# A change to a kernel

A Trainium2 kernel in raw Bass. Each change is traced through the code before it is run; then its result is given, and at the end why.

## The inputs

From the reference program:

~~~python
D_MODEL = 1024
BATCH = 1
SEQ = 512
DEPTH = 1
CTX_LEN = 256
GRID_W = 64
N_MIXERS = 2
EPS = 1e-6
N_MOD = 6
HG_EXPAND = 128
HG_HEADS = D_MODEL // HG_EXPAND
HG_DV = D_MODEL // HG_HEADS
HG_CHUNK = 64
N_HG_PROJ = 5
POOL_WINDOWS = (2, 4, 8, 16)
POOL_GROUPS = len(POOL_WINDOWS)
POOL_GDIM = D_MODEL // POOL_GROUPS
N_EXPERTS = 16
N_EXPERT_GROUPS = 4
EXPERTS_PER_GROUP = N_EXPERTS // N_EXPERT_GROUPS
TOP_K = 2
D_EXPERT = 256
DEPTH_2 = 2
CHUNK = 64
N_CONV_LAYERS = (DEPTH_2 + 1) // 2
N_GDN_LAYERS = DEPTH_2 // 2
CONV_WIDTH = 3
GDN_HEADS = 8
GDN_HEAD_DIM = D_MODEL // GDN_HEADS
GDN_QK_DIM = GDN_HEADS * GDN_HEAD_DIM
GDN_V_DIM = GDN_HEADS * GDN_HEAD_DIM
GDN_CONV_WIDTH = 4
GDN_IN_DIM = 2 * GDN_QK_DIM + 2 * GDN_V_DIM + 2 * GDN_HEADS
N_GROUPS = 8
EXPERTS_PER_GROUP_2 = 8
N_EXPERTS_2 = N_GROUPS * EXPERTS_PER_GROUP_2
D_EXPERT_2 = D_MODEL // 4
D_SHARED = D_MODEL // 2
MOE_BLOCK = 128
NORM_EPS = 1e-6
_drawn_inputs = setup_inputs
def setup_inputs(seed=0):
    out = dict(first_inputs(seed))
    for name, value in second_inputs(seed + 1).items():
        if name != "x":
            out[name + "_2"] = value
    return out
def setup_inputs(seed=0):
    import zlib
    import numpy as np
    out = dict(_drawn_inputs(seed))
    spreads = {}
    factors = {'ctx': 27.267,
     'c_ctx': 6.793,
     'hg_lb_bwd': 2.975,
     'gdn_norm_w_2': 14.11,
     'moe_group_b_2': 5.052,
     'moe_expert_b_2': 5.57,
     'hg_lb_fwd': 4.157}
    for name, (base, spread) in spreads.items():
        noise = np.random.default_rng([zlib.crc32(name.encode()), seed]).standard_normal(out[name].shape)
        drawn = base * np.exp(spread * noise) if base else spread * noise
        out[name] = __import__('jax').numpy.asarray(drawn.astype(out[name].dtype))
    for name, factor in factors.items():
        out[name] = (out[name] * factor).astype(out[name].dtype)
    return out
~~~

## The kernel

This version passes the check below. Parts that the changes do not touch are left out, as marked.

~~~python
F = 1024
NTOK = 512
NCTX = 256
EPS = 1e-6
class Dry:
    def __getattr__(self, name):
        return lambda *a, **k: self
    def __enter__(self):
        return self
    def __exit__(self, *a):
        return False
    def __gt__(self, other):
        return self
class Line:
# ... lines 15 to 18 left out
    def mark(self, *label):
        self.n += 1
        if label:
            self.marks[label] = (self.sem, self.n)
        return self.sem, 1
# ... lines 24 to 27 left out
    def wait_ge(self, *marks):
        for m in marks:
            if m is not None and m[1] > self.passed.get(m[0], 0):
                self.e.wait_ge(m[0], m[1])
                self.passed[m[0]] = m[1]
    def skip(self, before):
        if before:
            self.e.wait_ge(self.sem, before)
        if self.n > before:
            self.e.sem_inc(self.sem, self.n - before)
class Arrive:
# ... lines 39 to 45 left out
    def skip(self, e, before):
        if before:
            e.wait_ge(self.sem, 16 * before)
        if self.n > before:
            e.sem_inc(self.sem, 16 * (self.n - before))
class Turn:
    def __init__(self, which, held):
        self.which, self.held, self.n = list(which), held, 0
    def take(self, done):
        i = self.which[self.n % len(self.which)]
        self.n += 1
        before, self.held[i] = self.held.get(i), done
        return i, before
def program(nc, I, out):
# ... lines 60 to 71 left out
    def sb(name, shape, dt=f32):
        return ctx.enter_context(nc.sbuf_tensor(name, shape, dt))
    def sem(name):
        return ctx.enter_context(nc.semaphore(name))
# ... lines 76 to 82 stand in the diff
                pass
    ring = sb("ring", [128, RINGN * 2048])
    ar = sb("arena", [128, 32256])
    ident, ones, triS, b64 = (sb(n, [128, 128]) for n in ("ident", "ones", "triS", "b64"))
    trib, onesb = (sb(n, [128, 128], bf16) for n in ("trib", "onesb"))
    mf = sb("mf", [128, 128])
    mfi, mbi = sb("mfi", [128, 128], i32), sb("mbi", [128, 128], i32)
    mbc, mbsc, idc = (sb(n, [128, 64]) for n in ("mbc", "mbsc", "idc"))
    levc = [sb(f"lev{n}", [128, 64]) for n in (8, 16, 32, 64)]
    smask = sb("smask", [128, 768])
# ... lines 93 to 99 left out
    sc = sb("sc", [128, 24])
# ... lines 101 to 103 left out
    small = sb("small", [128, 256])
    lbc = sb("lbc", [128, 80])
    vec = sb("vec", [128, 432])
    PS = ctx.enter_context(nc.psum_tensor("PS", [128, 8, 512], f32))
    def view(off, *shape):
        n = 1
        for s in shape:
            n *= s
        v = ar[:, off:off + n]
        if len(shape) == 1:
            return v
        names = "abcd"[:len(shape)]
        return v.rearrange(f"p ({' '.join(names)}) -> p {' '.join(names)}", **dict(zip(names, shape)))
    def part(off):
        return second[AR0 + off][:, :].rearrange("p (k n) -> p k n", k=8)
    def bc(a, *shape):
        return a.to_broadcast([a.shape[0], *shape])
    marks, bank_of, slot_of, pair_of = {}, {}, {}, {}
    state = {}
    P, V, A, G = (Line(n, sem(n + "_done"), marks) for n in ("pe", "ve", "ac", "gp"))
    S = Line("sp", None, marks)
# ... lines 125 to 130 left out
    d_over = [[sem(f"d_over{j}_{i}") for i in range(n)] for j, n in enumerate((7, 8, 8))]
    def at(*label):
        m = marks.get(label)
        if m is None and not state["dry"]:
            raise KeyError(label)
        return m
# ... lines 137 to 146 left out
    def banks(*which):
        return Turn(which, state["banks"])
    def slots(*which):
# ... lines 150 to 152 left out
    def bank(*label):
        return PS[:, bank_of.get(label, 0), :]
    def take(turn, *label, done=None):
        bank_of[label], before = turn.take(done or ("ev", *label))
        if before:
            P.wait_ge(at(*before))
        return PS[:, bank_of[label], :]
    def mm(o, l, r, st, sp):
        return P.e.matmul(o, l, r, start=st, stop=sp)
    def mm3(o, l, r, st, sp):
        mm(o, l[0], r[0], st, False)
        mm(o, l[1], r[0], False, False)
        return mm(o, l[0], r[1], False, sp)
    def tr(o, i):
        return P.e.transpose(o, i, ident[:, :])
    def act(o, i, f, *label, **kw):
        A.wait_ge(A.here())
        A.e.activation(o, i, f, **kw).then_inc(*A.mark(*label))
    def tables():
        A.e.preload_act_table_set("natural_log_exp_and_others")
    def tt(o, a, b, op, *label):
        V.wait_ge(V.here())
        V.e.tensor_tensor(o, a, b, op).then_inc(*V.mark(*label))
# ... lines 176 to 181 left out
    def stt(o, a, s, b, op0, op1, *label):
        V.wait_ge(V.here())
        V.e.scalar_tensor_tensor(o, a, s, b, op0, op1).then_inc(*V.mark(*label))
    def red(o, a, op, *label):
        V.wait_ge(V.here())
        V.e.tensor_reduce(o, a, AX, op).then_inc(*V.mark(*label))
    def cp(o, a, *label):
        V.wait_ge(V.here())
        V.e.tensor_copy(o, a).then_inc(*V.mark(*label))
# ... lines 191 to 193 left out
    def gtt(o, a, b, op, *label):
        G.wait_ge(G.here())
        G.e.tensor_tensor(o, a, b, op).then_inc(*G.mark(*label))
    def gcp(o, a, *label):
        G.wait_ge(G.here())
        G.e.tensor_copy(o, a).then_inc(*G.mark(*label))
    def fill(o, v, *label):
        G.wait_ge(G.here())
        G.e.memset(o, v).then_inc(*G.mark(*label))
    def sel(o, i, pattern, base, cm, *label, op=ALU.is_ge, fillv=0.0):
        G.wait_ge(G.here())
        G.e.affine_select(out=o, in_=i, pattern=pattern, compare_op=op, fill=fillv,
                          base=base, channel_multiplier=cm).then_inc(*G.mark(*label))
    EXTRA = {8: 14336, 9: 4096, 10: 6144, 11: 29768}
    def unit(*label, k=8):
        s = slot_of.get(label, 0)
        a = ring[:, s * 2048:(s + 1) * 2048] if s < RINGN else view(EXTRA[s], 2048)
        return a.rearrange("p (k n) -> p k n", k=k)
    def load(turn, src, k, done, *label):
        slot_of[label], before = turn.take(done)
        if before:
            S.wait_ge(at(*before))
        S.e.dma_start(unit(*label, k=k), src).then_inc(*state["ring"][slot_of[label]].next("ld", *label))
    def cols_of(w, c0):
        return w[:, c0:c0 + 256].rearrange("(k p) n -> p k n", p=128)
# ... lines 219 to 223 left out
    def high(done, *label):
        pair_of[label], before = state["pairs"]["turn"].take(done)
        A.wait_ge(at("ld", *label), at(*before) if before else None)
        act(pair(*label)[0], unit(*label), ACT.Copy, "hi", *label)
    def low(*label):
        hi, lo = pair(*label)
        V.wait_ge(at("ld", *label), at("hi", *label))
# ... lines 231 to 234 left out
    crep = [view(15104 + 256 * i, 8, 32) for i in range(2)]
# ... lines 236 to 239 left out
    BM, N1, N2, LF, LB, CC = 0, 48, 56, 64, 80, 96
# ... lines 241 to 249 left out
    colA, colB, colC, colD = (cols[:, j * 128:(j + 1) * 128] for j in range(4))
    ROWV, PLACE, ROWS = {}, {}, []
    place = 0
    for name, src in (("gnorm", I["hg_gnorm"][0]), ("rb", I["router_b"]),
                      ("gb0", I["moe_group_b_2"][0]), ("eb0", I["moe_expert_b_2"][0]),
                      ("gb1", I["moe_group_b_2"][1]), ("eb1", I["moe_expert_b_2"][1]),
                      ("alog", I["gdn_a_log_2"][0]), ("dt", I["gdn_dt_bias_2"][0])):
        n = src.shape[0]
        ROWV[name] = vec[:, place:place + n]
        PLACE[name] = place
# ... lines 260 to 266 stand in the diff
    ABS1 = small[:, 0:48]
    hT = view(0, 8, 768)
    nd, la, lbm, lt = (lbc[:, 16 * i:16 * i + 16] for i in range(4))
    y_ds = {ne: nc.dram_tensor(f"y_d{ne}", ((ne + nov) * c_, F), f32, kind="Internal").ap()
            for ne, c_, nov in ((16, 128, 7), (64, 32, 32))}
    xn_d = nc.dram_tensor("xn_d", (NTOK, F), f32, kind="Internal").ap()
# ... lines 273 to 278 stand in the diff
        sel(v, ones[:, :].rearrange("p (j b) -> p j b", b=b), [[-b, 128 // b], [0, b]], 0, 1)
        sel(v, v, [[b, 128 // b], [0, b]], b - 1, -1)
    def consts_gp():
        fill(ident[:, :], 0.0)
# ... lines 283 to 287 left out
        gcp(trib[:, :], triS[:, :])
        gcp(onesb[:, :], ones[:, :])
        blockmask(b64, 64)
# ... lines 291 to 298 stand in the diff
            gtt(lev[i], lev[i], lev[i - 1], ALU.subtract)
        for o, m in zip((mbc, mbsc, idc, *levc), (mb, mbs, ident, *lev)):
# ... lines 301 to 307 stand in the diff
        G.wait_ge(G.here())
        G.e.iota(ioti[:, 0:4], pattern=[[128, 4]], base=1, channel_multiplier=1).then_inc(*G.mark())
        gcp(tok1[:, :], ioti[:, 0:4])
        G.wait_ge(G.here())
        G.e.tensor_scalar(tile128[:, :], tok1[:, :], tok1[:, 0:1], None, ALU.subtract).then_inc(*G.mark())
        G.wait_ge(G.here())
# ... lines 314 to 347 stand in the diff
    def first_sp():
        S.e.dma_start(xc, I["ctx"][0].rearrange("(t p) d -> p t d", p=128)).then_inc(*D("xc").next("ld", "xc"))
        S.e.dma_start(xl, I["x"][0].rearrange("(t p) d -> p t d", p=128)).then_inc(*D("xl").next("ld", "xl"))
        S.wait_ge(at("stage0"))
        for j, r, src in STAGED:
            S.e.dma_start(stage[r:r + src.shape[0], j, :], src).then_inc(*D("stage").next("ld", "stage"))
        turn = slots(*range(8))
        for n in range(8):
            mod_sp(n, turn)
# ... lines 357 to 373 stand in the diff
            for t in range(2):
                tr(b[:, t * 128:(t + 1) * 128], xc[:, t, k * 128:(k + 1) * 128])
# ... lines 376 to 378 left out
    def first_ve():
# ... lines 380 to 384 left out
        cp(crep[0][:, :, 0:2], sc[:, 0:16].rearrange("p (v k) -> p k v", k=8))
        cp(crep[1][:, :, 0], sc[:, 16:24], "crep")
        V.wait_ge(at("rs"))
# ... lines 388 to 395 stand in the diff
        for k in range(8):
            V.wait_ge(at("ps", "h", k))
            ts(hT[:, k, 0:256], bank("hc", k)[:, 0:256], ABS1[:, k:k + 1], ABS1[:, 8 + k:9 + k], ALU.mult, ALU.add, "ev", "hc", k)
    def first_ac():
# ... lines 400 to 403 left out
        A.wait_ge(at("ld", "xc"), at("ld", "xl"), at("eps"))
# ... lines 405 to 410 left out
        for k in range(8):
            A.wait_ge(at("ps", "h", k))
            act(hT[:, k, 256:768], bank("hl", k), ACT.Identity, "ev", "hl", k, scale=ABS1[:, 16 + k:17 + k], bias=ABS1[:, 24 + k:25 + k])
    v = view(6144, 6, F)
    sg = view(12288, 4, F)
# ... lines 416 to 421 stand in the diff
        turn = slots(0, 1)
        turn.n = 1
        load2(turn, cols_of(w_in, F), "v", 0)
# ... lines 425 to 428 left out
    def value_pe():
        P.end("first")
        meet(P, "first")
        turn = state["all"]
        for u in range(4):
            hi, lo = pair("v", u)
            P.wait_ge(at("hi", "v", u), at("lo", "v", u))
            for p in range(3):
                b = take(turn, "v", u, p)
                for t in (2 * p, 2 * p + 1):
                    c = slice(t * 128, (t + 1) * 128)
                    for k in range(8):
                        P.wait_ge(at("h2", k))
# ... lines 442 to 451 stand in the diff
            tt(nd[:, 8 * d:8 * d + 8], colA[:, c0 + 8:c0 + 16], colA[:, c0:c0 + 8], ALU.subtract, "nd")
        ts(la, nd, 0.0, None, ALU.max, None)
# ... lines 454 to 459 left out
        V.wait_ge(at("ld", "rows"))
# ... lines 461 to 464 left out
        for u in range(4):
            if u < 3:
                low("v", u + 1)
            for p in range(3):
                V.wait_ge(at("ps", "v", u, p))
# ... lines 470 to 480 stand in the diff
        act(lt, lt, ACT.Exp, scale=-1.0)
        act(lt, lt, ACT.Ln, "lt", bias=ones[:, 0:1])
        A.end("first")
        meet(A, "first")
        for k in range(8):
            act(h2[0][:, k, :], hT[:, k, :], ACT.Copy, "h2hi", k)
        for u in range(4):
            if u < 3:
# ... lines 489 to 495 stand in the diff
        meet(G, "first")
        fill(zrow, 0.0, "zrow")
        G.wait_ge(at("zrow"))
        for ne, c_, p in ((16, 128, 128), (64, 32, 128)):
# ... lines 500 to 527 stand in the diff
    def half_sp(key, h, done):
        c0 = {"q": 0, 0: 2 * F, 1: 3 * F}[key] + 128 * h
        S.wait_ge(at(*done))
        S.e.dma_start(hraw[key], w_in[:, c0:c0 + 128].rearrange("(k p) n -> p k n", p=128)).then_inc(*D(f"z{key}" if key != "q" else "zq").next("ld", "h", key, h))
    def ahead_sp(it):
# ... lines 533 to 546 stand in the diff
        for it in range(16):
            if it == 15:
                state["slots"].update({s_: ("ps", "z", 15) for s_ in (1, 2, 3)})
# ... lines 550 to 554 left out
    def lat_pe(bank_, slot, *label):
        hi, lo = h2p[slot]
        for k in range(8):
            P.wait_ge(at("hg2hi", k), at("hg2lo", k))
            i = mm3(bank_, (hi[:, k, :], lo[:, k, :]), (hg2[0][:, k, :], hg2[1][:, k, :]), k == 0, k == 7)
        i.then_inc(*P.mark("ps", *label))
    def proj_pe(it):
        h, d = it // 2, it % 2
        b = take(state["zl"], "zl", it)
        P.wait_ge(at("hi", "h", it), at("lo", "h", it))
# ... lines 565 to 572 stand in the diff
            b = take(state["q"], "q", h)
            P.wait_ge(at("hi", "hq", h), at("lo", "hq", h))
            lat_pe(b, 7, "q", h)
        yield
    def body_pe(it):
        h, d = it // 2, it % 2
        i_ = it % 2
        hc = slice(128 * h, 128 * h + 128)
        turn = state["body"]
        ba, bb = take(turn, "kda", it), take(turn, "kdb", it)
        P.wait_ge(at("ve", it), at("ge", it))
        for t in range(6):
# ... lines 585 to 621 stand in the diff
            pass
        mods_pe((12, 13))
        for it in range(16):
            B = body_pe(it)
# ... lines 626 to 632 stand in the diff
            next(Z, None)
            next(B)
# ... lines 635 to 640 left out
            next(B)
    def split_ac(key, it, slot):
# ... lines 643 to 652 stand in the diff
        if it % 2 == 0:
            split_ac("q", it, 7)
    def elem_ac(it):
        h, d = it // 2, it % 2
        c, i = 8 * d + h, it % 2
        if it:
            A.wait_ge(at("ve", it - 1), at("ge", it - 1))
# ... lines 660 to 663 left out
        A.wait_ge(at("ps", "zl", it))
# ... lines 665 to 670 left out
        act(T[1], T[1], ACT.Exp, scale=-1.0)
# ... lines 672 to 675 left out
        act(T[1], T[1], ACT.Exp, scale=-1.0)
        act(T[1], T[1], ACT.Ln, "l2", it, bias=ones[:, 0:1])
        A.wait_ge(at("t3", it))
# ... lines 679 to 691 stand in the diff
        yield
# ... lines 693 to 704 stand in the diff
        if d == 0:
            A.wait_ge(at("ps", "o", it), at("zero"))
            act(og[:, :, hc], bank("o", it).rearrange("p (t c) -> p t c", c=128), ACT.Copy, "ev", "o", it)
# ... lines 708 to 715 left out
        for _ in elem_ac(0):
# ... lines 717 to 720 left out
        for it in range(16):
# ... lines 722 to 746 left out
    def split_ve(key, it, slot):
        h = it // 2
        label = ("hq", h) if key == "q" else ("h", it)
        V.wait_ge(at("ld", "h", key, h), at("hi", *label))
        hi, lo = h2p[slot]
# ... lines 752 to 756 left out
    def elem_ve(it):
        h, d = it // 2, it % 2
        c, i = 8 * d + h, it % 2
        V.wait_ge(at("ev", "zl", it))
# ... lines 761 to 764 left out
        V.wait_ge(at("ge", it - 1) if it else at("zz"))
# ... lines 766 to 769 left out
        V.wait_ge(at("l2", it))
        tt(T[4], T[4], T[1], ALU.add)
# ... lines 772 to 785 stand in the diff
    def body_ve(it):
        h, d = it // 2, it % 2
# ... lines 788 to 798 stand in the diff
        if it:
# ... lines 800 to 818 stand in the diff
        if d == 1:
            V.wait_ge(at("ps", "o", it), at("ev", "o", it - 1))
            tt(og[:, :, hc], og[:, :, hc], bank("o", it).rearrange("p (t c) -> p t c", c=128), ALU.add, "ev", "o", it)
# ... lines 822 to 829 stand in the diff
        for _ in elem_ve(0):
            pass
        splits_ve(2)
        mods_ve((12, 13))
        for it in range(16):
            B = body_ve(it)
# ... lines 836 to 842 stand in the diff
            mods_ve(ms[0:1])
            next(B)
# ... lines 845 to 856 left out
    def elem_gp(it):
        h, d = it // 2, it % 2
        i = it % 2
        yield
# ... lines 861 to 878 stand in the diff
                pass
    def transposed2_pe(src, name, turn, *before):
        P.wait_ge(*before)
# ... lines 882 to 886 left out
    def transposed2_ve(dst, name, ab_=None, full=None):
# ... lines 888 to 896 left out
    def transposed2_ac(dst, name, ab_=None, full=None):
# ... lines 898 to 905 left out
    def row_gp(col, diag, name, *before):
        G.wait_ge(*before)
        gtt(diag.rearrange("p (k j) -> p k j", j=128), bc(ident[:, :].unsqueeze(1), 8, 128), bc(col.unsqueeze(2), 8, 128), ALU.mult, "diag", name)
    def row_pe(diag, name, turn):
        for n in range(2):
            b = take(turn, name, n)
            P.wait_ge(at("diag", name))
            mm(b, ones[:, :], diag[:, n * 512:(n + 1) * 512], True, True).then_inc(*P.mark("ps", name, n))
# ... lines 914 to 917 left out
    def gated_pe(a, name, u, turn, made):
        hi, lo = pair(name, u)
        P.wait_ge(at("hi", name, u), at("lo", name, u))
# ... lines 921 to 939 left out
    def gate_sp():
        turn = slots(0, 1)
# ... lines 942 to 945 left out
        S.e.dma_start(x, I["x"][0].rearrange("(t p) d -> p t d", p=128)).then_inc(*D("x").next("ld", "x"))
        turn = slots(2, 3, 0)
        for s_ in (2, 3):
# ... lines 949 to 951 left out
    def turn_gated_pe(u, turn):
        P.wait_ge(at("gated", u))
        for k in (2 * u, 2 * u + 1):
            b = take(turn, "oT", k)
            for t in range(4):
                i = tr(b[:, t * 128:(t + 1) * 128], og[:, t, k * 128:(k + 1) * 128])
            i.then_inc(*P.mark("ps", "oT", k))
    def gate_pe():
# ... lines 960 to 965 stand in the diff
            if u:
                turn_gated_pe(u - 1, turn)
# ... lines 968 to 976 left out
    def gate_ve():
# ... lines 978 to 997 left out
        V.wait_ge(at("ld", "x"), at("ev", "g1row", 1))
# ... lines 999 to 1029 left out
    def gate_gp():
# ... lines 1031 to 1038 left out
        for i, a in enumerate(abm):
            G.e.dma_start(a.rearrange("p (s k) -> p s k", k=8), ab_d[i].rearrange("s (p k) -> p s k", p=128),
                          allow_slow_non_contiguous=True).then_inc(*D("abp").next("ld", "abp"))
# ... lines 1042 to 1254 left out
        turn = state["units"]
# ... lines 1256 to 1260 left out
    def gate_up_pe(m, n):
        turn = state["units"]
        b2 = take(turn, "gu", m.i, n, 0), take(turn, "gu", m.i, n, 1)
        P.wait_ge(at("ev", "ta", m.i, n), at("ev", "tb", m.i, n))
        for w, b in enumerate(b2):
            P.wait_ge(*(at("ld", "m", m.i, n, w, h) for h in range(m.G_)))
# ... lines 1267 to 1277 left out
    def down_pe(m, n):
        turn = state["units"]
        b2 = take(turn, "down", m.i, n, 0), take(turn, "down", m.i, n, 1)
        P.wait_ge(at("ev", "hid", m.i, n), *(at("ld", "m", m.i, n, 2, h) for h in range(m.G_)))
# ... lines 1282 to 1287 left out
    def shared_pe(m):
        turn = state["side"]
        for p in range(2):
            for f in range(2):
                for w in range(2):
                    b, u = take(turn, "sh", m.i, p, f, w), unit("sh", m.i, p, w)
                    P.wait_ge(at("ld", "sh", m.i, p, w))
                    for k in range(8):
                        P.wait_ge(at("h2", m.i, k))
# ... lines 1297 to 1301 left out
        for t in range(4):
            for n in range(2):
                b = take(turn, "sd", m.i, t, n)
                P.wait_ge(at("ld", "sd", m.i, 0), at("ld", "sd", m.i, 1), at("ev", "sh", m.i, 1, 1, 1))
# ... lines 1306 to 1316 left out
    def prep_ve(m, step):
        if step == 0:
            V.wait_ge(at("ld", "abp"))
# ... lines 1320 to 1346 left out
    def tokens_pe(m, name, n0, n1):
        b = take(state["units"], name, m.i, done=({"tok": "idx", "tok2": "idx2"}[name], m.i))
        o = b[0:m.R, 0:n1 - n0]
        op3, _, obp, obt = one_hots(m, n1 - n0)
# ... lines 1351 to 1355 left out
    def moe_pe(m):
        some, state["units"], state["side"] = banks(*range(7)), banks(*range(6)), banks(6, 7)
        take(banks(7), "L", m.i)
        for t in range(4):
            b2 = take(some, "h2T", m.i, t, 0), take(some, "h2T", m.i, t, 1)
            P.wait_ge(at("xn", m.before, t))
# ... lines 1362 to 1372 left out
        for _ in range(m.gap - 1):
# ... lines 1374 to 1393 left out
        for _ in more:
# ... lines 1395 to 1432 left out
        for _ in range(n):
# ... lines 1434 to 1452 left out
        hi = m.hh.bitcast(i32)
# ... lines 1454 to 1460 left out
    def unit_hots(m, n0, n1, *label):
        n = n1 - n0
        _, oba, obp, obt = one_hots(m, n)
# ... lines 1464 to 1477 left out
    def route_ve(m):
# ... lines 1479 to 1501 left out
        V.e.tensor_tensor(four(m.elm), four(m.el), bc(m.ohg.unsqueeze(3), 4, NE // eg, eg), ALU.mult).then_inc(*V.mark())
# ... lines 1503 to 1527 left out
    def gates_of_ve(m, step):
        if m.i == 0:
            if step == 1:
                cand = RTX[:, 1024:1024 + 128].rearrange("p (t n e) -> p t n e", n=2, e=16)
                V.wait_ge(V.here())
                V.e.tensor_tensor(cand, m.oh.rearrange("p (t n) e -> p t n e", n=2), bc(m.L.unsqueeze(2), 4, 2, 16), ALU.mult).then_inc(*V.mark())
# ... lines 1534 to 1551 left out
    def more_places_ve(m, step):
        NE, NTH, NOV = m.NE, m.NTH, m.NOV
        if step == 0:
# ... lines 1555 to 1561 left out
            V.e.tensor_tensor_scan(m.ove, ones[:, 0:NE], m.nov, 0.0, ALU.mult, ALU.add).then_inc(*V.mark())
# ... lines 1563 to 1600 left out
        for _ in range(m.gap):
# ... lines 1602 to 1618 left out
        for _ in more:
# ... lines 1620 to 1666 left out
    def moe_ac(m):
        for t in range(4):
            A.wait_ge(at("xn", m.before, t))
            A.e.dma_start(xn_d[128 * t:128 * t + 128, :], XN[:, t, :]).then_inc(*D(f"xn_d{m.i}").next("xn_d", m.i))
            h2T_ac(m, t)
        A.wait_ge(at("ld", "abp"))
# ... lines 1673 to 1684 left out
        for _ in range(m.gap):
# ... lines 1686 to 1731 left out
    def moe_gp(m):
# ... lines 1733 to 1736 left out
        for n in range(m.NS):
            gather_gp(m, n)
            if n == 3:
                G.wait_ge(at("sq2", m.before, 3))
# ... lines 1741 to 1767 left out
        turn = slots(0, 1, 2, 3)
# ... lines 1769 to 1773 left out
    def conv_pe():
        turn = state["all"]
        transposed2_pe(XN, "c0", turn, at("xn", "m0", 3))
        for n, (p, s) in enumerate(TODO):
            wp = pair("cv", n)
            P.wait_ge(at("hi", "cv", n), at("lo", "cv", n))
            b2 = take(turn, "cv", n, 0), take(turn, "cv", n, 1)
            for f, b in enumerate(b2):
                c = slice(f * 128, (f + 1) * 128)
                for k in range(8):
                    P.wait_ge(at("hi", "c0", k), at("lo", "c0", k))
# ... lines 1785 to 1823 left out
    def conv_ac():
# ... lines 1825 to 1828 left out
        for n in weights_of(CVS, lambda w: high(last_of(w), *w)):
# ... lines 1830 to 1832 left out
            for f in range(2):
                ft = 2 * p + f
                if s == 1:
                    A.wait_ge(at("ps", "cv", n, f), at("ev", "cv", n - 2, f) if p else at("lo", "c0", 7))
# ... lines 1837 to 1898 left out
    def gates_first_pe():
        turn = state["all"]
# ... lines 1901 to 1905 left out
        P.wait_ge(at("ld", "wba"), at("wba0"))
# ... lines 1907 to 1911 left out
    def gates_pe():
        turn = state["all"]
# ... lines 1914 to 1916 left out
        tr(b[:, 0:128], baT).then_inc(*P.mark("ps", "bat"))
# ... lines 1918 to 1922 left out
        for x_, (m, src) in enumerate(((mf, gg), (b64, gg), (ident, beta))):
# ... lines 1924 to 1965 left out
    def gates_first_ac():
        A.wait_ge(at("x", "m1", 3))
# ... lines 1968 to 1977 left out
        act(g1, g1, ACT.Exp, scale=-1.0)
# ... lines 1979 to 1991 left out
        for _ in range(12):
# ... lines 1993 to 1995 left out
        for _ in range(8):
            next(N, None)
            next(U)
        for _ in N:
# ... lines 2000 to 2009 left out
        for _ in U:
            pass
    def heads_sp():
        for j, (s, h) in enumerate(GW):
            S.wait_ge(at("lo", "gw", j - 2) if j > 1 else at(*state["slots"][0]))
            c0 = F * s + 128 * h
            S.e.dma_start(graw[j % 2], wi[:, c0:c0 + 128].rearrange("(k p) n -> p k n", p=128)).then_inc(*D(f"z{j % 2}").next("ld", "gw", j))
    def units_pe():
        for j in range(32):
            hi, lo = gparts[j % 2]
            b = take(state["pre"], "pre", j)
            P.wait_ge(at("hi", "gw", j), at("lo", "gw", j))
            for k in range(8):
                P.wait_ge(at("hi", "hG", k), at("lo", "hG", k))
# ... lines 2024 to 2028 left out
    def norm_pe(i):
        for g in range(2):
            b = take(state["norm"], "bc", g, i)
            P.wait_ge(at("xp", g, i))
            mm(b, ones[:, :], XP, True, True).then_inc(*P.mark("ps", "bc", g, i))
# ... lines 2034 to 2036 left out
        for m in range(4):
            b = take(state["norm"], "nr", m, i)
            P.wait_ge(at("rr", m, i))
            mm(b, ones[:, :], RR, True, True).then_inc(*P.mark("ps", "nr", m, i))
# ... lines 2041 to 2051 left out
    def rows_of(name, i, s):
        T = Ts[i % 2]
# ... lines 2054 to 2059 left out
    def sol_pe(i):
        turn, T = state["sol"], Ts[i % 2]
        bk2, bq = take(turn, "kk", i), take(turn, "qk", i)
        P.wait_ge(*(at("made", m, i) for m in range(4)))
        for b, s, label in ((bk2, 1, "kk"), (bq, 0, "qk")):
# ... lines 2065 to 2129 left out
    def low_unit(j):
        hi, lo = gparts[j % 2]
        V.wait_ge(at("ld", "gw", j), at("hi", "gw", j))
        tt(lo, graw[j % 2], hi.bitcast(f32), ALU.subtract, "lo", "gw", j)
    def units_ve():
        def tap(j, i):
            s, h = GW[j]
            if s < 3:
                w, dst, b = 3 - i, tile_of(j), bank("pre", j)
# ... lines 2139 to 2221 left out
    def high_unit(j):
        A.wait_ge(at("ld", "gw", j), at("ps", "pre", j - 2) if j > 1 else at(*state["before gdn"][j]))
# ... lines 2224 to 2245 left out
    def norm_ac(i):
        T = Ts[i % 2]
# ... lines 2248 to 2288 left out
    def norm_gp(i):
        T = Ts[i % 2]
# ... lines 2291 to 2328 left out
    def out_pe(u, p):
        hi, lo = pair("go", u)
# ... lines 2331 to 2366 left out
        turn = state["all"] = banks(4, 5, 6, 7, 0, 1, 2, 3)
# ... lines 2368 to 2483 left out
        turn = slots(3, 0)
# ... lines 2485 to 2555 left out
    for engine in (sync, tensor, vector, scalar, gpsimd):
# ... lines 2557 to 2586 left out
~~~

## The check

Each version is built for the chip and then run in the instruction-level simulator with its race detector on. The run must end, and the outputs must be finite and agree with the reference within bounds. A version can fail by a data race, a semaphore race, a deadlock, NaN or inf, wrong values, a read of memory that it has not written, or a refusal by the build. The simulator fills memory that was never written with NaN and refuses most reads of bytes that still belong to an earlier tile.

## Change 1, to the kernel above

~~~diff
--- before.py
+++ after.py
@@ -76,7 +76,7 @@
     RINGN = 8
     second = {}
     AR0 = RINGN * 2048
-    for at_, n in ((2048, 2 * 2048), (2 * 2048, 2 * 2048), (4 * 2048, 4 * 2048), *((AR0 + o, 4096) for o in (6144, 8192, 12288, 16384, 18432, 20480, 27136)),
+    for at_, n in ((2048, 2 * 2048), (6 * 2048 + 1024, 1024), (AR0 + 30976, 1024), (2 * 2048, 2 * 2048), (4 * 2048, 4 * 2048), *((AR0 + o, 4096) for o in (6144, 8192, 12288, 16384, 18432, 20480, 27136)),
                    *((AR0 + o, 6144) for o in (0, 17408, 23552))):
         with nc.sbuf_tensor(f"before{at_}", [128, at_], f32):
             with nc.sbuf_tensor(f"second{at_}", [128, n], f32r) as second[at_]:
@@ -260,7 +260,6 @@
         ROWS.append((ROWV[name], src))
         place += n
     mrows = [view(15616 + 256 * i, 256) for i in range(2)]
-    mtmp = view(16128, 4)
     m1 = mod1[:, :].rearrange("p (f v) -> p f v", v=2)
     m2 = [mod2[:, 48 * i:48 * i + 48] for i in range(2)]
     rs = small[:, 64:80]
@@ -273,6 +272,7 @@
     x_d = nc.dram_tensor("x_d", (NTOK, F), f32, kind="Internal").ap()
     ALL = range(8)
     mb, mbs, *lev = (view(256 + 128 * i, 128) for i in range(6))
+    mfull = view(1280, 128)
     ioti = view(0, 128).bitcast(i32)
     def blockmask(o, b):
         v = o[:, :].rearrange("p (j b) -> p j b", b=b)
@@ -291,8 +291,9 @@
         sel(mf[:, :], b64[:, :], [[1, 128]], 0, -1)
         sel(mb[:, :], b64[:, :], [[-1, 128]], 0, 1)
         sel(mbs[:, :], b64[:, :], [[-1, 128]], -1, 1)
-        gcp(mfi[:, :], mf[:, :])
-        gcp(mbi[:, :], mb[:, :])
+        for mi, way in ((mfi, 1), (mbi, -1)):
+            sel(mfull, ones[:, :], [[way, 128]], 0, -way)
+            gcp(mi[:, :], mfull)
         for m, b in zip(lev, (8, 16, 32, 64)):
             blockmask(m, b)
         for i in (3, 2, 1):
@@ -301,7 +302,7 @@
             for half in (slice(0, 64), slice(64, 128)):
                 gcp(o[half, :], m[half, half])
         fill(smask[:, :], 1.0)
-        fill(smask[:, :].rearrange("p (n c) -> p n c", c=64)[:, :, 0:1], 0.0)
+        fill(smask[:, :].rearrange("p (n c) -> p n c", c=128)[:, :, 0:1], 0.0)
         G.wait_ge(G.here())
         G.e.iota(ioti, pattern=[[1, 128]], base=0, channel_multiplier=0).then_inc(*G.mark())
         gcp(iota[:, :], ioti)
@@ -314,34 +315,37 @@
         G.e.tensor_scalar(thr[:, 0:16], iota[:, 1:17], 32.0, None, ALU.mult).then_inc(*G.mark())
         G.wait_ge(G.here())
         G.e.tensor_scalar(thr[:, 16:24], iota[:, 1:9], 128.0, None, ALU.mult).then_inc(*G.mark("consts"))
-    MODS = [(I["w_mod"][0], u, 0, 2, colA[:, BM:BM + 48], m1) for u in range(24)]
-    MODS += [(I["ada_w_2"][i], u, 1, 1, colB[:, 48 * i:48 * i + 48], m2[i].unsqueeze(2)) for i in range(2) for u in range(24)]
+    MODS = [(I["w_mod"][0], 0, 2, colA[:, BM:BM + 48], m1)]
+    MODS += [(I["ada_w_2"][i], 1, 1, colB[:, 48 * i:48 * i + 48], m2[i].unsqueeze(2)) for i in range(2)]
     def mod_sp(n, turn):
-        load(turn, cols_of(MODS[n][0], 256 * MODS[n][1]), 8, ("ps", "mod", n), "mod", n)
-    def mod_pe(n, turn):
-        which = MODS[n][2]
-        w = unit("mod", n)
-        b = take(turn, "mod", n)
-        P.wait_ge(at("ld", "mod", n), at("crep"))
-        for half in range(2):
+        c, r = 1024 * (n % 24 // 4), 256 * (n % 4)
+        load(turn, MODS[n // 24][0][r:r + 256, c:c + 1024].rearrange("(k p) n -> p k n", p=128), 2, ("ps", "mod", n), "mod", n)
+    def mod_pe(n):
+        which = MODS[n // 24][1]
+        w, g, r = unit("mod", n, k=2), n // 4, n % 4
+        b = PS[:, 3, 0:256]
+        P.wait_ge(at("ld", "mod", n), at("crep"), at("ev", "mod", g - 1) if r == 0 and g else None)
+        for k in range(2):
             for j in range(4):
-                i = mm(b[32 * j:32 * j + 32, 0:256], crep[which][:, 4 * half + j, :], w[:, 4 * half + j, :], half == 0, half == 1)
+                i = mm(b[32 * j:32 * j + 32, :], crep[which][:, 2 * r + k, :], w[:, k, 256 * j:256 * j + 256], r == 0 and k == 0, r == 3 and k == 1)
         i.then_inc(*P.mark("ps", "mod", n))
-    def mod_turn_pe(n, turn):
-        b = take(turn, "modt", n)
-        P.wait_ge(at("ev", "mod", n))
+    def mod_turn_pe(g, turn):
+        b = take(turn, "modt", g)
+        P.wait_ge(at("ev", "mod", g))
         for f in range(2):
-            i = tr(b[:, f * 128:(f + 1) * 128], mrows[n % 2][:, f * 128:(f + 1) * 128])
-        i.then_inc(*P.mark("ps", "modt", n))
+            i = tr(b[:, f * 128:(f + 1) * 128], mrows[g % 2][:, f * 128:(f + 1) * 128])
+        i.then_inc(*P.mark("ps", "modt", g))
     def mod_ac(n):
-        A.wait_ge(at("ps", "mod", n), at("ps", "modt", n - 2) if n > 1 else None)
-        act(mrows[n % 2], bank("mod", n)[:, 0:256], ACT.Copy, "ev", "mod", n)
-    def mod_ve(n):
-        _, u, _, nv, bias, dest = MODS[n]
-        t3 = mtmp[:, 0:2 * nv].rearrange("p (f v) -> p f v", v=nv)
-        V.wait_ge(at("ps", "modt", n))
-        red(t3, bank("modt", n)[:, 0:256].rearrange("p (f j v) -> p f v j", j=4, v=32)[:, :, 0:nv, :], ALU.add, "ev", "modt", n)
-        tt(dest[:, 2 * u:2 * u + 2, :], t3, bc(bias[:, 2 * u:2 * u + 2].unsqueeze(2), 2, nv), ALU.add, "mod", n)
+        g = n // 4
+        if n % 4 == 3:
+            A.wait_ge(at("ps", "mod", n), at("ps", "modt", g - 2) if g > 1 else None)
+            act(mrows[g % 2], PS[:, 3, 0:256], ACT.Copy, "ev", "mod", g)
+    def mod_ve(g):
+        _, _, nv, bias, dest = MODS[g // 6]
+        c = slice(8 * (g % 6), 8 * (g % 6) + 8)
+        V.wait_ge(at("ps", "modt", g))
+        tt(dest[:, c, :].rearrange("p (j f) v -> p f j v", f=2), bank("modt", g)[:, 0:256].rearrange("p (f j v) -> p f j v", j=4, v=32)[:, :, :, 0:nv],
+           bc(bias[:, c].rearrange("p (j f) -> p f j", f=2).unsqueeze(3), 2, 4, nv), ALU.add, "ev", "modt", g)
     def ab(dst, g, mod, ch, *label):
         stt(dst[:, 0:8], mod[:, 8 * ch + 8:8 * ch + 16], 1.0, g, ALU.add, ALU.mult)
         cp(dst[:, 8:16], mod[:, 8 * ch:8 * ch + 8], *label)
@@ -357,17 +361,17 @@
         for o, src in ROWS:
             S.e.dma_start(o, src.partition_broadcast(128)).then_inc(*D("rows").next("ld", "rows"))
     def first_pe():
-        turn = state["all"] = banks(*ALL)
+        turn = state["all"] = banks(0, 1, 2, 4, 5, 6, 7)
         b = take(turn, "cols")
         P.wait_ge(at("ident"), at("ld", "stage"))
         for j in range(4):
             i = tr(b[:, j * 128:(j + 1) * 128], stage[:, j, :])
         i.then_inc(*P.mark("ps", "cols"))
         for n in range(8):
-            mod_pe(n, turn)
-            if n:
-                mod_turn_pe(n - 1, turn)
-        mod_turn_pe(7, turn)
+            mod_pe(n)
+            if n == 4:
+                mod_turn_pe(0, turn)
+        mod_turn_pe(1, turn)
         P.wait_ge(at("xn"))
         for k in range(8):
             b, b2 = take(turn, "hc", k), take(turn, "hl", k)
@@ -388,8 +392,8 @@
         for t in range(6):
             xt = xc[:, t, :] if t < 2 else xl[:, t - 2, :]
             ts(xt, xt, rs[:, t:t + 1], None, ALU.mult, None, "xn")
-        for n in range(8):
-            mod_ve(n)
+        for g in range(2):
+            mod_ve(g)
         ab(ABS1[:, 0:16], colA[:, N1:N1 + 8], m1[:, :, 1], 0)
         ab(ABS1[:, 16:32], colA[:, N1:N1 + 8], m1[:, :, 0], 0, "ab1")
         V.wait_ge(at("consts"))
@@ -416,6 +420,7 @@
     og = view(16384, 4, F)
     h2 = part(17408), part(23552)
     hg2 = (part(0)[:, :, 256:768], second[2 * 2048][:, :].rearrange("p (k n) -> p k n", k=8))
+    hc3 = [second[o][:, 256 * (k % 4):256 * (k % 4) + 256] for k, o in zip(range(8), [6 * 2048 + 1024] * 4 + [AR0 + 30976] * 4)]
     w_in = I["hg_w_in"][0]
     zrow = view(16384, F)
     def value_sp():
@@ -442,10 +447,8 @@
                         i = mm3(b[:, (t % 2) * 256:(t % 2) * 256 + 256], (h2[0][:, k, c], h2[1][:, k, c]),
                                 (hi[:, k, :], lo[:, k, :]), k == 0, k == 7)
                 i.then_inc(*P.mark("ps", "v", u, p))
-            mod_pe(8 + u, turn)
-            if u:
-                mod_turn_pe(8 + u - 1, turn)
-        mod_turn_pe(11, turn)
+            mod_pe(8 + u)
+        mod_turn_pe(2, turn)
     def value_ve():
         low("v", 0)
         for d, c0 in enumerate((LF, LB)):
@@ -470,11 +473,16 @@
                 cp(v[:, 2 * p:2 * p + 2, 256 * u:256 * u + 256], bank("v", u, p).rearrange("p (t n) -> p t n", t=2), "ev", "v", u, p)
             for k in (2 * u, 2 * u + 1):
                 cp(hg2[1][:, k, :], h2[1][:, k, 256:768].bitcast(f32), "hg2lo", k)
-            if u:
-                mod_ve(8 + u - 1)
-        mod_ve(11)
+            if u == 3:
+                for k in range(4):
+                    V.wait_ge(at("ps", "v", 2, 2))
+                    cp(hc3[k], h2[1][:, k, 0:256].bitcast(f32), "hclo", k)
+            elif u:
+                for k in (2 * u + 2, 2 * u + 3):
+                    cp(hc3[k], h2[1][:, k, 0:256].bitcast(f32), "hclo", k)
+        mod_ve(2)
     def value_ac():
-        state["pairs"]["turn"] = Turn((0, 1), {0: ("ps", "mod", 5), 1: ("ps", "mod", 7)})
+        state["pairs"]["turn"] = Turn((1, 0), {0: ("ps", "mod", 5), 1: ("ps", "mod", 7)})
         high(("ps", "v", 0, 2), "v", 0)
         A.wait_ge(at("nd"))
         act(lt, nd, ACT.Abs)
@@ -489,7 +497,7 @@
                 high(("ps", "v", u + 1, 2), "v", u + 1)
             for k in (2 * u, 2 * u + 1):
                 A.wait_ge(at("h2", k))
-                act(hg2[0][:, k, :], h2[0][:, k, 256:768].bitcast(f32), ACT.Copy, "hg2hi", k)
+                act(part(0)[:, k, :], h2[0][:, k, :].bitcast(f32), ACT.Copy, "hg2hi", k)
             mod_ac(8 + u)
     def value_gp():
         G.end("first")
@@ -500,28 +508,28 @@
             o = y_ds[ne][ne * c_:, :]
             G.e.dma_start(o.rearrange("(t p) d -> p t d", p=p), bc(zrow[0:p].unsqueeze(1), o.shape[0] // p, F)).then_inc(*D("zero").next("zero"))
     P0 = 20480
-    qt_, kt_, kd, qcz = [], [], [], []
+    qt_, kt_, kd, qx, cx = [], [], [], [], []
     for o in (P0, 12288):
         qt_.append(view(o, 512))
         kt_.append(view(o + 512, 512))
         kd.append(view(o + 1024, 768))
-        qcz.append(view(o + 1792, 8, 128))
-    kdz = view(P0 + 2816, 12, 128)
-    scT = [view(P0 + 4352, 4, 128), view(P0 + 4864, 4, 128)]
-    Sall = view(P0 + 5376, 8, 128)
-    Stm = view(P0 + 6400, 2, 128)
-    qT = view(P0 + 6656, 512)
-    T = [view(P0 + 7168 + 768 * i, 768) for i in range(6)]
-    dec = [small[:, 80:92], small[:, 160:172]]
-    ch = lambda a: a.rearrange("p (n c) -> p n c", c=64)
+        qx.append(view(o + 1792, 512))
+        cx.append(view(o + 2304, 4, 2, 64))
+    kdT = view(P0 + 2816, 6, 128)
+    scT = [view(P0 + 3584, 4, 128), view(P0 + 4096, 4, 128)]
+    Sall = view(P0 + 4608, 4, 128)
+    Stm = view(P0 + 5120, 128)
+    qT = view(P0 + 5376, 512)
+    T = [view(P0 + 5888 + 768 * i, 768) for i in range(6)]
+    cross = view(P0 + 5888 + 512, 512)
+    dec = [small[:, 80:86], small[:, 160:166]]
+    tiles = lambda a: a.rearrange("p (t c) -> p t c", c=128)
+    blocks = lambda a: a.rearrange("p (t b c) -> p t b c", b=2, c=64)
     hs = small[:, 96:128].rearrange("p (t h) -> p t h", h=8)
     hraw = {key: ring[:, o:o + 1024].rearrange("p (k n) -> p k n", k=8)
             for key, o in ((0, 2048), ("q", 3072), (1, 6 * 2048))}
     h2p = {s_: [second[4 * 2048][:, (s_ - 4) * 2048 + 1024 * i:(s_ - 4) * 2048 + 1024 * i + 1024].rearrange("p (k n) -> p k n", k=8)
                 for i in range(2)] for s_ in (5, 7)}
-    hq3 = qT.rearrange("p (n b c) -> p n b c", b=2, c=64)
-    he3 = T[2][:, 0:512].rearrange("p (n b c) -> p n b c", b=2, c=64)
-    hz4 = [q.rearrange("p (n b) c -> p n b c", b=2) for q in qcz]
     MODS_OF = [[] for _ in range(16)]
     for n in range(14, 72):
         MODS_OF[(n - 14) // 4].append(n)
@@ -533,14 +541,14 @@
         h, d = it // 2, it % 2
         if d == 0:
             half_sp("q", h + 1, ("lo", "hq", h))
-        half_sp(d, h + 1, ("ps", "z", it))
+        half_sp(d, h + 1, ("lo", "h", it))
     def hgrn_sp():
         half_sp(0, 0, ("ps", "mod", 10))
         half_sp("q", 0, ("ps", "mod", 10))
-        half_sp(1, 0, ("ps", "modt", 11))
+        half_sp(1, 0, ("ps", "modt", 2))
         ahead_sp(0)
         turn = slots(0, 4)
-        state["slots"][4] = ("ps", "modt", 11)
+        state["slots"][4] = ("ps", "modt", 2)
         ahead_sp(1)
         for n in (12, 13):
             mod_sp(n, turn)
@@ -565,8 +573,10 @@
         lat_pe(b, 5, "zl", it)
         yield
         b = take(state["z"], "z", it)
+        hi, lo = h2p[5]
         for k in range(8):
-            i = mm(b[:, 0:256], hraw[d][:, k, :], hT[:, k, 0:256], k == 0, k == 7)
+            P.wait_ge(at("hclo", k))
+            i = mm3(b[:, 0:256], (hi[:, k, :], lo[:, k, :]), (part(0)[:, k, 0:256], hc3[k]), k == 0, k == 7)
         i.then_inc(*P.mark("ps", "z", it))
         yield
         if d == 0:
@@ -585,37 +595,41 @@
             i = tr((ba if t < 4 else bb)[:, (t % 4) * 128:(t % 4) * 128 + 128], kd[i_][:, t * 128:(t + 1) * 128])
         i.then_inc(*P.mark("ps", "kd", it))
         bs = take(turn, "sc", it)
+        kb, qb = d, 1 - d
         for p in range(4):
-            i = mm(bs[:, p * 128:(p + 1) * 128], kt_[i_][:, p * 128:(p + 1) * 128], qt_[i_][:, p * 128:(p + 1) * 128], True, True)
+            for b in range(2):
+                c = slice(p * 128 + 64 * b, p * 128 + 64 * b + 64)
+                mm(bs[64 * b:64 * b + 64, c], kt_[i_][:, c], qt_[i_][:, c], True, True)
+            c = p * 128 + 64 * qb
+            i = mm(bs[64 * kb:64 * kb + 64, c:c + 64], cx[i_][:, p, kb, :], cx[i_][:, p, qb, :], True, True)
         i.then_inc(*P.mark("ps", "sc", it))
         yield
         yield
-        for s0 in (0, 4, 8):
+        for s0 in (0, 4):
             b = take(turn, "kv", it, s0)
             P.wait_ge(at("ev", "kda", it), at("ev", "kdb", it))
-            for x_, n in enumerate(state_order(d)[s0:s0 + 4]):
-                i = mm(b[:, x_ * 128:(x_ + 1) * 128], kdz[:, n, :], v[:, n // 2, hc], True, True)
+            for x_, t in enumerate(state_order(d)[s0:s0 + 4]):
+                i = mm(b[:, x_ * 128:(x_ + 1) * 128], kdT[:, t, :], v[:, t, hc], True, True)
             i.then_inc(*P.mark("ps", "kv", it, s0))
         yield
         b = take(turn, "o", it)
-        P.wait_ge(at("ev", "sc", it), at("ev", "kv", it, 8))
+        P.wait_ge(at("ev", "sc", it), at("ev", "kv", it, 4))
         for p in range(4):
             o = b[:, p * 128:(p + 1) * 128]
             mm(o, scT[d][:, p, :], v[:, 2 + p, hc], True, False)
-            for n in (2 * p, 2 * p + 1):
-                i = mm(o, qcz[i_][:, n, :], Sall[:, n, :], False, n % 2 == 1)
+            i = mm(o, qx[i_][:, p * 128:(p + 1) * 128], Sall[:, p, :], False, True)
         i.then_inc(*P.mark("ps", "o", it))
         yield
         yield
     def state_order(d):
-        return list(range(11)) if d == 0 else [3, 2, 1, 0] + list(range(11, 4, -1))
+        return [0, 1, 2, 3, 4] if d == 0 else [1, 0, 5, 4, 3]
     def mods_pe(ns):
         for n in ns:
-            mod_pe(n, state["body"])
-            if n > 12:
-                mod_turn_pe(n - 1, state["body"])
+            mod_pe(n)
+            if n > 12 and n % 4 == 0:
+                mod_turn_pe(n // 4 - 1, state["body"])
     def hgrn_pe():
-        state["q"], state["zl"], state["z"], state["body"] = banks(0), banks(1), banks(2), banks(*range(3, 8))
+        state["q"], state["zl"], state["z"], state["body"] = banks(0), banks(1), banks(2), banks(*range(4, 8))
         for _ in proj_pe(0):
             pass
         for _ in proj_pe(1):
@@ -626,7 +640,7 @@
             Z = proj_pe(it + 2) if it < 14 else iter(())
             ms = MODS_OF[it]
             if it == 15:
-                mod_turn_pe(71, state["body"])
+                mod_turn_pe(17, state["body"])
             next(B)
             mods_pe(ms[0:1])
             next(B)
@@ -643,10 +657,10 @@
         h = it // 2
         label = ("hq", h) if key == "q" else ("h", it)
         if it < 2:
-            A.wait_ge(at("ps", "modt", 11))
+            A.wait_ge(at("ps", "modt", 2))
         elif key == "q":
             A.wait_ge(at("ps", "q", h - 1))
-        A.wait_ge(at("ld", "h", key, h), at("ps", "zl", it - 1) if key != "q" and it else None)
+        A.wait_ge(at("ld", "h", key, h), at("ps", "z", it - 1) if key != "q" and it else None)
         act(h2p[slot][0], hraw[key], ACT.Copy, "hi", *label)
     def splits_ac(it):
         split_ac(it % 2, it, 5)
@@ -679,13 +693,14 @@
         act(T[3], T[3], ACT.Exp, "kk", it, scale=-1.0, bias=lbm[:, c:c + 1])
         yield
         A.wait_ge(at("x0", it))
-        act(T[1][:, 0:512], T[0][:, 0:512], ACT.Exp, "e1", it)
+        act(T[1][:, 256:768], T[0][:, 0:512], ACT.Exp, "e1", it)
         act(T[0][:, 0:512], T[0][:, 0:512], ACT.Exp, "e2", it, scale=-1.0)
         act(T[2][:, 0:512], T[5][:, 256:768], ACT.Exp, "e4", it)
+        A.wait_ge(at("x5", it))
+        act(cross, cross, ACT.Exp, "e5", it)
         if it > 1:
-            A.wait_ge(at("ev", "kv", it - 2, 8))
-        c5 = ch(T[5])
-        act(dec[i], (c5[:, :, 63:64] if d == 0 else c5[:, :, 0:1])[:, :, 0], ACT.Exp, "dec", it)
+            A.wait_ge(at("ev", "kv", it - 2, 4))
+        act(dec[i], tiles(T[5])[:, :, 127 if d == 0 else 0], ACT.Exp, "dec", it)
         A.wait_ge(at("x4", it))
         act(T[4], T[4], ACT.Exp, "e3", it)
         yield
@@ -693,12 +708,9 @@
     def body_ac(it):
         h, d = it // 2, it % 2
         hc = slice(128 * h, 128 * h + 128)
-        kz = kdz.rearrange("p (t b) c -> p t b c", b=2)
-        yield
-        b4 = bank("kdb", it)[:, 0:256].rearrange("p (t c) -> p t c", c=128)
+        yield
         A.wait_ge(at("ps", "kd", it))
-        act(kz[0:64, 4:6, 0, :], b4[0:64], ACT.Copy)
-        act(kz[64:128, 4:6, 1, :], b4[64:128], ACT.Copy, "ev", "kdb", it)
+        act(kdT[:, 4:6, :], tiles(bank("kdb", it)[:, 0:256]), ACT.Copy, "ev", "kdb", it)
         yield
         yield
         yield
@@ -772,14 +784,21 @@
         o5, i4 = (T[5], T[4]) if d == 0 else (T[5][:, ::-1], T[4][:, ::-1])
         V.wait_ge(V.here())
         V.e.tensor_tensor_scan(o5, smask[:, :], i4, 0.0, ALU.mult, ALU.add).then_inc(*V.mark("cum", it))
+        ch = lambda a: a.rearrange("p (n c) -> p n c", c=64)
         c5 = ch(T[5])
         V.wait_ge(at("t3", it))
         tt(ch(T[0][:, 0:512]), c5[:, 4:12, :], bc(c5[:, 4:12, 31:32] if d == 0 else c5[:, 4:12, 32:33], 8, 64), ALU.subtract, "x0", it)
+        c4 = blocks(T[5][:, 256:768])
+        border = bc(c4[:, :, 0, 63:64] if d == 0 else c4[:, :, 1, 0:1], 4, 64)
+        tt(ch(T[0][:, 512:768]), c4[:, :, 1 - d, :], border, ALU.subtract)
+        tt(ch(T[1][:, 0:256]), border, c4[:, :, d, :], ALU.subtract, "x5", it)
         yield
         V.wait_ge(at("e2", it), at("kk", it), at("ps", "o", it - 2) if it > 1 else at("zz"))
         tt(kt_[i], T[3][:, 256:768], T[0][:, 0:512], ALU.mult)
         V.wait_ge(at("e4", it), at("ev", "q", h))
-        tt(hz4[i][:, :, 0, 0:64], hq3[:, :, 0, :], he3[:, :, 0, :], ALU.mult)
+        tt(qx[i], qT, T[2][:, 0:512], ALU.mult)
+        V.wait_ge(at("e5", it))
+        tt(cx[i][:, :, d, :], blocks(T[3][:, 256:768])[:, :, d, :], ch(T[1][:, 0:256]), ALU.mult)
         V.wait_ge(at("e3", it))
         tt(kd[i], T[3], T[4], ALU.mult, "ve", it)
         yield
@@ -788,11 +807,8 @@
         i = it % 2
         hc = slice(128 * h, 128 * h + 128)
         yield
-        kz = kdz.rearrange("p (t b) c -> p t b c", b=2)
-        a4 = bank("kda", it).rearrange("p (t c) -> p t c", c=128)
         V.wait_ge(at("ps", "kd", it))
-        cp(kz[0:64, 0:4, 0, :], a4[0:64])
-        cp(kz[64:128, 0:4, 1, :], a4[64:128], "ev", "kda", it)
+        cp(kdT[:, 0:4, :], tiles(bank("kda", it)), "ev", "kda", it)
         V.wait_ge(at("ps", "sc", it), V.here())
         V.e.copy_predicated(scT[d], bc((mfi, mbi)[d][:, :].unsqueeze(1), 4, 128), bank("sc", it).rearrange("p (t c) -> p t c", c=128)).then_inc(*V.mark("ev", "sc", it))
         yield
@@ -800,19 +816,19 @@
             V.wait_ge(at("ps", "o", it - 1))
         V.wait_ge(at("dec", it))
         before = None
-        for s0 in (0, 4, 8):
+        for s0 in (0, 4):
             b = bank("kv", it, s0)
             V.wait_ge(at("ps", "kv", it, s0))
             some = state_order(d)[s0:s0 + 4]
-            for x_, n in enumerate(some):
+            for x_, t in enumerate(some):
                 s_ = s0 + x_
                 kv = b[:, x_ * 128:(x_ + 1) * 128]
-                dst = Stm[:, s_ % 2, :] if s_ < 3 else Sall[:, s_ - 3 if d == 0 else 10 - s_, :]
+                dst = Sall[:, s_ - 1 if d == 0 else 4 - s_, :] if s_ else Stm
                 label = ("ev", "kv", it, s0) if x_ == len(some) - 1 else ()
                 if s_ == 0:
                     cp(dst, kv, *label)
                 else:
-                    stt(dst, before, dec[i][:, n:n + 1], kv, ALU.mult, ALU.add, *label)
+                    stt(dst, before, dec[i][:, t:t + 1], kv, ALU.mult, ALU.add, *label)
                 before = dst
         yield
         yield
@@ -822,8 +838,8 @@
         yield
     def mods_ve(ns):
         for n in ns:
-            if n > 12:
-                mod_ve(n - 1)
+            if n > 12 and n % 4 == 0:
+                mod_ve(n // 4 - 1)
     def hgrn_ve():
         splits_ve(0)
         splits_ve(1)
@@ -836,7 +852,7 @@
             E = elem_ve(it + 1) if it < 15 else iter(())
             ms = MODS_OF[it]
             if it == 15:
-                mod_ve(71)
+                mod_ve(17)
                 low("g", 0)
             next(E, None)
             next(B)
@@ -861,18 +877,18 @@
         G.wait_ge(at("sp", it), G.here())
         gtt(T[3], T[2], T[0], ALU.add, "t3", it)
         yield
-        c5 = ch(T[5])
+        c6 = tiles(T[5])
         G.wait_ge(at("cum", it))
-        gtt(ch(T[4]), bc(c5[:, :, 63:64] if d == 0 else c5[:, :, 0:1], 12, 64), c5, ALU.subtract, "x4", it)
+        gtt(tiles(T[4]), bc(c6[:, :, 127:128] if d == 0 else c6[:, :, 0:1], 6, 128), c6, ALU.subtract, "x4", it)
         yield
         G.wait_ge(at("e1", it), at("ev", "q", h), at("ps", "o", it - 2) if it > 1 else None)
-        gtt(qt_[i], qT, T[1][:, 0:512], ALU.mult)
-        G.wait_ge(at("e4", it))
-        gtt(hz4[i][:, :, 1, 64:128], hq3[:, :, 1, :], he3[:, :, 1, :], ALU.mult, "ge", it)
+        gtt(qt_[i], qT, T[1][:, 256:768], ALU.mult)
+        G.wait_ge(at("e5", it))
+        gtt(cx[i][:, :, 1 - d, :], blocks(qT)[:, :, 1 - d, :], T[0][:, 512:768].rearrange("p (n c) -> p n c", c=64), ALU.mult, "ge", it)
         yield
     def hgrn_gp():
-        G.wait_ge(at("ps", "modt", 11), at("h2", 7), at("hg2lo", 7), at("hg2hi", 7))
-        for o in (qcz[0], qcz[1], kdz, scT[0], scT[1]):
+        G.wait_ge(at("ps", "modt", 2), at("h2", 7), at("hg2lo", 7), at("hg2hi", 7), at("hclo", 3))
+        for o in scT:
             fill(o, 0.0, "zz")
         for it in range(16):
             for _ in elem_gp(it):
@@ -960,6 +976,7 @@
         turn = state["all"]
         P.end("hgrn")
         meet(P, "hgrn")
+        turn = state["all"] = banks(*ALL)
         row_pe(view(10240, F), "g1row", turn)
         for u in range(4):
             gated_pe(hg2, "g", u, turn, lambda k: (at("hg2hi", k), at("hg2lo", k)))
~~~

### Trace

1. Hunks in order:
- Two f32r aliases are added: ring 13312..14336 and arena 30976..32000.
- `mtmp` goes. `mfull` is arena 1280..1408.
- `mfi`/`mbi` become full 128 triangles, and `smask` resets every 128.
- `mod_*` use row slices, accumulating four units in PSUM bank 3.
- `first_pe` leaves out bank 3. `hc3` is added.
- Value phase: `hclo` copies, pair order (1, 0), `hg2hi` covers all 768 columns.
- The hgrn buffers are re-laid: `qx`, `cx`, `kdT`, four `Sall`, six `dec`.
- `half_sp` and `split_ac` waits change, and z becomes `mm3`.
- Scores are three 64-blocks per tile, with five states. Body banks are 4..7. `elem_*` changes.
- `gate_pe` returns to eight banks.

2. Mod arithmetic. For n = 5: g = 1, r = 1, c = 1024, and rows 256..511 are viewed as `p k n` with k = 2, 2048 floats, exactly one slot. `crep[which][:, 2 * r + k, :]` takes k-blocks 2 and 3, which match those rows. Quadrant j holds columns 256j..256j+255. After the transpose, the bank column is 128f + 32j + v, and the field is 8(g%6) + 2j + f. The destination `"p (j f) v -> p f j v"` has that order, and so does the bias. Shapes are [128,2,4,nv] for all three. The last unit, n = 71, gives g = 17, MODS[2], c = 5120, r = 3: in range. Groups 0 and 1 fill fields 0..15 before `ab`, and group 2 fills 16..23.

3. Does accumulation survive in bank 3? Start is set only at r == 0 and k == 0, once per quadrant j. The Trainium skill's PSUM page makes the clear cover one bank by the quadrants written, so j = 1 does not clear j = 0. No turn up to the gate contains bank 3: (0,1,2,4..7), then 0, 1, 2 and 4..7. Reuse is held by `at("ev", "mod", g - 1)`. At the gate, bank 3 returns with no holder, yet its last reader is the copy of group 17, and `mod_turn_pe(17)` makes PE wait for that copy.

4. Are turns issued for every group? `mod_turn_pe` runs 0 (n = 4), 1, 2 (end of value), 3 at n = 16, up to 16 at n = 68, and 17 at it == 15. n = 12 is excluded by `n > 12`. `mods_ve` mirrors this. `mrows[g % 2]` waits for turn g-2. PE at n = 16 waits for the copy after n = 15; the old code also waited for the copy of n-1 at that point, so the ACT position asked for is the same.

5. Pairs and `hc3`. Order (1,0) puts v0 in pair 1, v1 in 0, v2 in 1, v3 in 0. From the aliases, pair 1 is ring slots 6 and 7. `hc3[0..3]` occupies the second half of slot 6; V writes it after `at("ps", "v", 2, 2)`, and v3 is elsewhere. `hraw[1]` is 12288..13312, disjoint. Slots 5 and 7 are `h2p`. `hc3[4..7]` is written at u = 1 (4,5) and u = 2 (6,7), past the end of `T`: 20480 + 5888 + 4608 = 30976. It is also past `h2`, which ends at 29696. All eight k get an `hclo` mark, last k = 3.

6. Could `T` overwrite `h2[1]` before the `hclo` reads end? G waits for `hclo` 3. V is later in its own chain of waits. A waits for `ps zl`, which needs `("lo", "h", 0)`, issued by V after all `hclo` copies with completion waits between. This closes.

7. `part(0)[:, k, :]` now overwrites `hT` columns 0..255 as well. The copy waits `at("h2", k)`; the lines producing that mark are left out, but it already guards columns 256..767 of the same k. z then uses hi×hi, lo×hi and hi×`hc3`, a complete three-term product.

8. z reads `h2p[5]`, so a stale wait would race. `split_ac` now waits for `ps z it-1`. Slot 5's low half is written after `hi`, hence also after z. `hraw[d]` is now read only by the two splits, and `("lo", "h", it)` follows both. At the start: PE z0 precedes anything needing split 1; split 2 needs z1, which needs the evacuations of element step 0, ahead of it on ACT. Steady positions are in left-out lines, so no cycle can be shown there.

9. Layout at P0: `cx` ends 2816, `kdT` 3584, `scT` 4608, `Sall` 5120, `Stm` 5248, `qT` 5376..5888. The second set ends at 12288 + 2816 = 15104, where `crep` begins. `cross` starts at T[0]+512, spans 512, and equals T[0][512:768] plus T[1][0:256].

10. Maths, d = 0: keys in block 0 get exp(border − cum), queries in block 1 get exp(cum − border), with border at 63. d = 1: keys in block 1, queries in block 0, border at 64. PE writes rows 64kb, columns 64qb with exactly these. Diagonal blocks keep the midpoint scaling. Exponents of the cross terms point to decay. `qx` uses cum from the tile start, `kd` end − cum, `dec` element 127 or 0.

11. States, d = 0: order 0..4, tile 1 to `Sall[0]`, tile 4 to `Sall[3]`. d = 1: 1,0,5,4,3: after tile 0 `Sall[3]` serves tile 5; after tile 3 `Sall[0]` serves tile 2. The group s0 = 4 has one matmul and carries the label that `o` awaits. `Stm` takes s_ = 0 only.

12. One score quarter is never written by PE. Does `copy_predicated` read unwritten PSUM? Banks 4..7 carry full 128×512 value outputs earlier (twelve takes over seven banks). The stale quarter is masked: way = 1 keeps j ≥ p, way = -1 keeps p ≥ j, and `scT` is zero-filled. Output rows start at 0 or 64, legal column tiles.

13. Element-step ordering. V writes T[0][512:768] after `t3`, so G's read is over, and T[1][0:256] after `l2`. A writes T[1][256:768], disjoint, and exponentiates `cross` after `x5`. V and G both wait for `e5`. Next-iteration writes by A wait for `ve` and `ge`. `cx`/`qx` reuse waits for `ps o it-2`. `dec` reuse waits for `ev kv it-2, 4`.

14. Four body banks: kda 4, kdb 5, sc 6, kv0 7, kv4 4 (waits `ev kda`), o 5 (waits `ev kdb`), next kda 6 (waits `ev sc`). Inserting modt shifts by one, and each wait still names an evacuation that precedes in V or A order. No cycle appears.

15. `mfull` holds only constants; `at("consts")` is later in G order, and its overlap with `hT` resembles `mb`'s. Its other neighbours are left out, as are any later users of `mfi`, `smask` or the pair turn.

16. No printed line shows a fault. The riskiest new access is z's longer read of `h2p[5]`, closed by `at("ps", "z", it - 1)`; next is the masked stale score quarter, closed by the full value writes. The forecast is a pass, with remaining doubt on left-out positions of the ACT splits.

Verdict before the run: it passes the check (chance of passing: 79 in 100).

### Result

The version passed the check. It also gave the right result on a Trainium2 chip.

## Why change 1 passed

A near version failed with a data race:

~~~text
PsumBankConflict: PSUM bank conflict (core 0): PE WRITE(PS) and the earlier Activation READ(PS) both use PSUM bank 3, partitions 0-31, and nothing orders them: the earlier instruction is Activation instruction #11 and engine PE is only synchronized with Activation instructions through #2.
Prior Instruction I-27710 : ACT Activation wait:S[ac_done]>=10 out=[dt.float32@arena_set+15616:[[32256, 128], [1, 256]]] in=[dt.float32@PS_set+1536:[[4096, 128], [1, 256]], 0, 1, 0] func=ActivationFunctionType.Copy  update:S[ac_done]++1
[cut]
~~~

From that version to this one:

~~~diff
--- before.py
+++ after.py
@@ -321,11 +321,9 @@
         c, r = 1024 * (n % 24 // 4), 256 * (n % 4)
         load(turn, MODS[n // 24][0][r:r + 256, c:c + 1024].rearrange("(k p) n -> p k n", p=128), 2, ("ps", "mod", n), "mod", n)
-    def mod_bank(g):
-        return PS[:, 3, 256 * (g % 2):256 * (g % 2) + 256]
     def mod_pe(n):
         which = MODS[n // 24][1]
         w, g, r = unit("mod", n, k=2), n // 4, n % 4
-        b = mod_bank(g)
-        P.wait_ge(at("ld", "mod", n), at("crep"), at("ev", "mod", g - 2) if r == 0 and g > 1 else None)
+        b = PS[:, 3, 0:256]
+        P.wait_ge(at("ld", "mod", n), at("crep"), at("ev", "mod", g - 1) if r == 0 and g else None)
         for k in range(2):
             for j in range(4):
@@ -342,5 +340,5 @@
         if n % 4 == 3:
             A.wait_ge(at("ps", "mod", n), at("ps", "modt", g - 2) if g > 1 else None)
-            act(mrows[g % 2], mod_bank(g), ACT.Copy, "ev", "mod", g)
+            act(mrows[g % 2], PS[:, 3, 0:256], ACT.Copy, "ev", "mod", g)
     def mod_ve(g):
         _, _, nv, bias, dest = MODS[g // 6]
@@ -890,5 +888,5 @@
         yield
     def hgrn_gp():
-        G.wait_ge(at("ps", "modt", 2), at("h2", 7), at("hg2lo", 7), at("hg2hi", 7))
+        G.wait_ge(at("ps", "modt", 2), at("h2", 7), at("hg2lo", 7), at("hg2hi", 7), at("hclo", 3))
         for o in scT:
             fill(o, 0.0, "zz")
~~~

The easiest break was PSUM bank 3. Four row units now accumulate there, ScalarE copies the sum out, and PE starts the next group in the same bank. `at("ev", "mod", g - 1) if r == 0 and g else None` makes the first matmul of each group after group 0 wait for the previous group's copy, and no bank turn before the gate contains bank 3.

The near version alternated the halves `256 * (g % 2)` and waited only for `g - 2`. Its message shows ScalarE reading `PS_set+1536`, which is 3 × 512, the first half of bank 3, into arena 15616, which is `mrows[0]`: an even group. The PE instruction is not named. It is likely a matmul of group 1, issued before `mod_turn_pe(0)` could wait for the copy. The columns differ but the bank is one. The deciding rule is in the message and in the Trainium skill's PSUM page: order accesses by bank and quadrant, not by address.

The added `at("hclo", 3)` matters too. `scT` fills arena 24064..25088, and `h2[1][:, 1, 0:256]` lies at 24320..24576, read by V after `hg2lo` 7. Removing only that wait was not run.

The trace in hindsight. Step 3 decided it: single start per group, no turn containing bank 3, and reuse held by `at("ev", "mod", g - 1)`. It treated the wait as a reuse guard and did not spell out that another half of the same bank would also conflict. Step 6 named the `hclo` 3 wait; the overlap with `scT` recounts to k = 1 only. Steps 5, 7, 8, 14 and 15 rest partly on left-out lines: the `pair` layout, the `h2` marks, the steady order of the ACT splits and later users. The pass settles the no-cycle doubt of step 8 for this build, and the chip run gave the right result.

To carry over. When PSUM use moves to one fixed bank with a group being read out while the next begins, check that the next group's first matmul waits for the copy of the group just before it; separate column halves of one bank do not remove the conflict.
